# A change to a kernel

A Trainium2 kernel in Tile. Each change is traced through the code before it is run; then its result is given, and at the end why.

## The inputs

From the reference program:

~~~python
D_MODEL = 1024
BATCH = 1
SEQ = 512
DEPTH = 2
N_MIXERS = 2
N_GLA_LAYERS = (DEPTH + 1) // 2
N_SB_LAYERS = DEPTH // 2
D_FF = 2816
EPS = 1e-6
GLA_HEADS = 4
GLA_DK = D_MODEL // 2
GLA_DV = D_MODEL
GLA_HK = GLA_DK // GLA_HEADS
GLA_HV = GLA_DV // GLA_HEADS
GLA_GATE_RANK = 16
GLA_GATE_TAU = 16.0
GLA_CHUNK = 64
GLA_IN_COLS = GLA_DK + GLA_DK + GLA_DV + GLA_DV + GLA_GATE_RANK
SB_HEADS = 16
SB_HD = D_MODEL // SB_HEADS
SB_QBLOCK = 128
SB_IN_COLS = 3 * D_MODEL
kernel_name = "hybrid_gla_stickbreaking_macaron"
_drawn_inputs = setup_inputs
def setup_inputs(seed: int = 0) -> dict:
    key = jax.random.key(seed)
    ks = jax.random.split(key, 24)
    f32 = jnp.float32
    def nrm(k, shape, fan_in, gain=1.0):
        return jax.random.normal(k, shape, f32) * (gain * fan_in ** -0.5)
    def gain(k, shape):
        return 1.0 + 0.02 * jax.random.normal(k, shape, f32)
    return {
        "x": jax.random.normal(ks[0], (BATCH, SEQ, D_MODEL), f32),
        "ffn1_norm": gain(ks[1], (DEPTH, D_MODEL)),
        "ffn1_w_gate": nrm(ks[2], (DEPTH, D_MODEL, D_FF), D_MODEL),
        "ffn1_w_up": nrm(ks[3], (DEPTH, D_MODEL, D_FF), D_MODEL),
        "ffn1_w_down": nrm(ks[4], (DEPTH, D_FF, D_MODEL), D_FF),
        "mix_norm": gain(ks[5], (DEPTH, D_MODEL)),
        "ffn2_norm": gain(ks[6], (DEPTH, D_MODEL)),
        "ffn2_w_gate": nrm(ks[7], (DEPTH, D_MODEL, D_FF), D_MODEL),
        "ffn2_w_up": nrm(ks[8], (DEPTH, D_MODEL, D_FF), D_MODEL),
        "ffn2_w_down": nrm(ks[9], (DEPTH, D_FF, D_MODEL), D_FF),
        "gla_w_in": nrm(ks[10], (N_GLA_LAYERS, D_MODEL, GLA_IN_COLS), D_MODEL),
        "gla_w_gk2": nrm(ks[11], (N_GLA_LAYERS, GLA_GATE_RANK, GLA_DK), GLA_GATE_RANK),
        "gla_b_gk": 0.1 * jax.random.normal(ks[12], (N_GLA_LAYERS, GLA_DK), f32),
        "gla_o_norm": gain(ks[13], (N_GLA_LAYERS, GLA_HV)),
        "gla_w_out": nrm(ks[14], (N_GLA_LAYERS, GLA_DV, D_MODEL), GLA_DV),
        "sb_w_in": nrm(ks[15], (N_SB_LAYERS, D_MODEL, SB_IN_COLS), D_MODEL),
        "sb_w_out": nrm(ks[16], (N_SB_LAYERS, D_MODEL, D_MODEL), D_MODEL),
        "final_norm": gain(ks[17], (D_MODEL,)),
    }
def setup_inputs(seed=0):
    import zlib
    import numpy as np
    out = dict(_drawn_inputs(seed))
    spreads = {}
    factors = {'ffn1_norm': 3.835, 'ffn2_norm': 5.783, 'gla_o_norm': 15.75, 'final_norm': 8.246}
    for name, (base, spread) in spreads.items():
        noise = np.random.default_rng([zlib.crc32(name.encode()), seed]).standard_normal(out[name].shape)
        drawn = base * np.exp(spread * noise) if base else spread * noise
        out[name] = __import__('jax').numpy.asarray(drawn.astype(out[name].dtype))
    for name, factor in factors.items():
        out[name] = (out[name] * factor).astype(out[name].dtype)
    return out
~~~

## The kernel

This version passes the check below. Parts that the changes do not touch are left out, as marked.

~~~python
from contextlib import ExitStack
import numpy as np
import concourse.bass as bass
import concourse.tile as tile
from concourse import mybir
from concourse.masks import make_identity
from concourse._compat import with_exitstack
F32 = mybir.dt.float32
F32R = mybir.dt.float32r
BF16 = mybir.dt.bfloat16
U8 = mybir.dt.uint8
I32 = mybir.dt.int32
AF = mybir.ActivationFunctionType
ALU = mybir.AluOpType
PSUM = bass.MemoryType.PSUM
P = 128
T = 512
D = 1024
KD = D // P
FF = 2816
NT = T // P
EPS = 1e-6
LEVELS = (64, 32, 16, 8, 4, 2, 1)
NEG = -1.0e30
@with_exitstack
def decoder(ctx: ExitStack, tc: tile.TileContext, a: dict, out: bass.AP):
    nc = tc.nc
    cp = ctx.enter_context(tc.tile_pool(name="cp", bufs=1))
    xp = ctx.enter_context(tc.tile_pool(name="xp", bufs=1))
    np_ = ctx.enter_context(tc.tile_pool(name="np", bufs=8))
    wp = ctx.enter_context(tc.tile_pool(name="wp", bufs=4))
    sp = ctx.enter_context(tc.tile_pool(name="sp", bufs=1))
    pp = ctx.enter_context(tc.tile_pool(name="pp", bufs=1, space=PSUM))
# ... lines 34 to 36 left out
    def psum(name, tag=None):
        if tag is None:
            tag = order[turn_[0] % 8]
            turn_[0] += 1
        return pp.tile([P, T], F32, tag=tag, bufs=banks[tag], name=name)
    ident = cp.tile([P, P], F32, name="ident")
    make_identity(nc, ident)
    gT = cp.tile([P, 51], F32, name="gT")
    nc.vector.memset(gT[:, 50:51], 1.0)
    ones = gT[:, 50:51].to_broadcast([P, P])
    xs = [xp.tile([P, T], F32, name=f"x{k}") for k in range(KD)]
    def mm(ps, l, r, first, last):
        st["pe"] = nc.tensor.matmul(ps, l, r, start=first, stop=last).ins
    def two(m):
        return m.rearrange("p (h n) -> p n h", h=2)
    def four(m):
        return m.rearrange("p (h t n) -> p t n h", h=2, t=2)
    def pairs(ps):
        return ps.rearrange("p (n h) -> p n h", h=2)
    def quads(ps):
        return ps.rearrange("p (t n h) -> p t n h", t=2, h=2)
    def back_by(ps, u):
        return ps.rearrange("p (m u) -> p u m", u=u)
    def like(x, u):
        return x.rearrange("p (u m) -> p u m", u=u)
    def mm2(ps, l, r, first, last):
        mm(pairs(ps), l, two(r), first, last)
    def mm3(ps, wh, wl, mh, ml, first, last, o=pairs, m=two):
        ps, mh, ml = o(ps), m(mh), m(ml)
        mm(ps, wh, mh, first, False)
        mm(ps, wl, mh, False, False)
        mm(ps, wh, ml, False, last)
    class Chunk:
        def __init__(self, src, n, m):
            self.src, self.n, self.m, self.t = src, n, m, None
            self.pool = None
            self.few = False
        def load(self):
            if self.t is None:
                if self.pool is not None:
                    self.t = self.pool.tile([P, self.n, self.m], F32, tag="raw0", bufs=4, name="raw0")
                elif self.few:
                    self.t = st["few"].tile([P, self.n, self.m], F32, tag="rawd", bufs=2, name="rawd")
                else:
                    self.t = wp.tile([P, self.n, self.m], F32, tag="raw", bufs=2, name="raw")
                nc.sync.dma_start(self.t, self.src)
            return self.t
    class Entry:
        def __init__(self, units, body):
            self.units, self.body, self.W = units, body, None
        def split(self):
            if self.W is None:
                self.W = []
                for ch, view, n, m in self.units:
# ... lines 91 to 93 left out
                    h, l = (pool.tile([P, n, m], F32R, tag=tag + t, bufs=bufs, name="w" + t) for t in "hl")
# ... lines 95 to 100 left out
        def __init__(self):
            self.q, self.pos, self.cur = [], 0, None
# ... lines 103 to 116 left out
        def step(self, n=1):
            while n > 0:
                if self.cur is None:
                    self.cur = self.start()
                if next(self.cur, self) is self:
                    self.cur = None
                else:
                    n -= 1
        def finish(self):
            if self.cur is not None:
                for _ in self.cur:
                    pass
                self.cur = None
        def entries(self, n):
            self.finish()
            for _ in range(n):
                for _ in self.start():
                    pass
    feed = Feed()
    def cols(w, c0, n):
        return w[:, c0 : c0 + n].rearrange("(k p) c -> p k c", p=P)
    def feat(ch, f, evac, tag=None, defer=None, part=KD // 2, o=pairs, m=two):
        def body(W):
            (wh, wl), = W
            ps = psum("ps_f", tag)
            for ks in (range(0, part), range(part, KD)):
                for k in ks:
                    mm3(ps, wh[:, k], wl[:, k], st["h"][k], st["l"][k], k == 0, k == KD - 1, o, m)
                if ks[-1] == KD - 1:
                    if defer is None:
                        evac(ps)
                    else:
                        defer.append((evac, ps))
                yield
        feed.q.append(Entry([(ch, lambda t: t[:, :, f * P : (f + 1) * P], KD, P)], body))
    def tok(w, c0, evac, tag=None):
        ch = Chunk(cols(w, c0, 256), KD, 256)
        def body(W):
# ... lines 155 to 182 left out
            def done(m, dh=dh, accs=accs):
                k = dh * 4 + m
                x = like(xs[k], 2)
                nc.vector.scalar_tensor_tensor(
                    out=x, in0=back_by(accs[m], 2), scalar=scale, in1=x, op0=ALU.mult, op1=ALU.add
                )
                if nxt is not None:
                    nxt(k)
            def acc(m, dh=dh, accs=accs):
                if m == len(accs):
                    accs.append(psum("ps_b", tags[dh * 4 + m]))
                return accs[m]
            def prod(W, u, kk, m, f, acc=acc):
                wh, wl = W[u]
                s = slice(m * P, (m + 1) * P)
                mm3(acc(m), wh[:, kk, s], wl[:, kk, s], hs[f][0], hs[f][1], f == 0, f == nf - 1)
            if nf == KD and late:
                def body(W, prod=prod, done=done):
                    for ms in ((0, 1), (2, 3)):
                        for f in range(nf - late):
                            for m in ms:
                                prod(W, f // 2, f % 2, m, f)
                            if f % 2:
                                yield
                    for m in range(4):
                        for f in range(nf - late, nf):
                            prod(W, f // 2, f % 2, m, f)
                        done(m)
                        yield
# ... lines 212 to 214 left out
                def body(W, f0=f0, prod=prod, done=done):
                    if f0 + 2 < nf:
                        for kk in range(2):
                            for m in range(4):
                                prod(W, 0, kk, m, f0 + kk)
                            yield
                    else:
                        for m in range(4):
                            for kk in range(2):
                                prod(W, 0, kk, m, f0 + kk)
                            done(m)
                            yield
# ... lines 227 to 255 left out
        def body(W):
            for i in range(NT):
                for dh in range(2):
                    ps = psum("ps_bt")
                    for f in range(nf):
                        wh, wl = W[dh * (nf // 2) + f // 2]
                        hh, hl = (quads(t)[:, i % 2, :, i // 2] for t in hs[f])
                        mm2(ps, hh, wh[:, f % 2], f == 0, False)
                        mm2(ps, hh, wl[:, f % 2], False, False)
                        mm2(ps, hl, wh[:, f % 2], False, f == nf - 1)
                    done(dh, i, ps)
            yield
        feed.q.append(Entry(units, body))
    st = {}
    def sumsq(k):
        if k == 0:
            st["ss"] = sp.tile([P, T], F32, tag="ss", name="ss")
            nc.scalar.activation(st["ss"], xs[k], AF.Square)
        else:
            sq = sp.tile([P, T], F32, tag="sq", name="sq")
            nc.scalar.activation(sq, xs[k], AF.Square)
            nc.vector.tensor_tensor(out=st["ss"], in0=st["ss"], in1=sq, op=ALU.add)
    def prep(k, gi):
        if k == 0:
            st["nh"], st["nl"] = [None] * KD, [None] * KD
        g = gT[:, gi * KD + k : gi * KD + k + 1]
        h = np_.tile([P, T], F32R, tag="xh", name="xh")
        l = np_.tile([P, T], F32R, tag="xl", name="xl")
        nc.scalar.activation(h, xs[k], AF.Copy, scale=g)
        nc.vector.scalar_tensor_tensor(
            out=l, in0=xs[k], scalar=g, in1=h.bitcast(F32), op0=ALU.mult, op1=ALU.subtract
        )
        st["nh"][k], st["nl"][k] = h, l
        sumsq(k)
    def stats_a(tag=None):
        if st["ss"] is None:
            sums = st["sums"]
        else:
            ps = psum("ps_st", tag)
            for i in range(NT):
                mm(ps[:, i : i + 1], st["ss"][:, i * P : (i + 1) * P], ones[:, 0:1], True, True)
            sums = ps[:, 0:NT]
        st["r4"] = rstd(sums, NT)
    def rstd(sums, n, more=None):
        v = sp.tile([P, n], F32, tag="rv", bufs=2, name="rv")
# ... lines 301 to 303 left out
        y = sp.tile([P, n], F32, tag="r4", bufs=2, name="r4")
        q = sp.tile([P, n], F32, tag="rq", bufs=2, name="rq")
# ... lines 306 to 322 left out
        r4 = sp.tile([P, n], F32, tag="r4", bufs=2, name="r4")
        nc.vector.tensor_tensor(out=r4, in0=y, in1=q, op=ALU.mult)
        return r4
    def stats_b(tag=None, turned=False):
        ps = psum("ps_R", tag)
        dgs = sp.tile([P, T], F32, tag="ss", name="dg")
# ... lines 329 to 334 left out
        st["R"] = sp.tile([P, T], F32, tag="sq", name="R")
        nc.vector.tensor_copy(st["R"], ps)
        if turned:
            st["Rq"] = sp.tile([P, T], F32, tag="Rq", name="Rq")
            nc.vector.tensor_copy(quads(st["Rq"]), four(ps))
    def two_halves(between=None, n=2):
        feed.finish()
        g = [feed.start() for _ in range(n)]
        for i in range(3):
            for x in g:
                next(x, None)
            if i == 0 and between is not None:
                between()
    def new_norm():
        st["h"], st["l"] = st["nh"], st["nl"]
    def flush(deferred):
        for evac, ps in deferred:
            evac(ps)
        deferred.clear()
    def exp_ln_tables(after):
        with tc.issue_after(after):
            st["tab"] = nc.scalar.preload_act_table_set("natural_log_exp_and_others").ins
    def act(o, i, fn, **kw):
        with tc.issue_after(st["tab"]):
            st["last"] = nc.scalar.activation(o, i, fn, **kw).ins
    class FFN:
        GROUPS = ((0, 2), (2, 4), (4, 6), (6, 8), (8, 9), (9, 11))
        NORMED, SEVEN = 6, 3
        SEVEN_UP = (2, 3, 4, 5, 6, 7, 8, 9, 10)
        def __init__(self, wg, wu, wd, gi, nxt, first=False, last=False):
            self.gi, self.normed, self.first = gi, False, first
            self.evac_g_, self.evac_u_ = self.evac_g, lambda ps: self.evac_u(ps, 0)
# ... lines 367 to 416 left out
        def seven(self, ch, group=None):
            H = T // 2
            s12, v = [None], {}
            def sums_12(t):
                s = s12[0] = self.tp.tile([P, KD, P], F32, tag="s", bufs=4, name="s12")
                nc.vector.tensor_tensor(out=s[:, 0:4], in0=t[:, 0:4, P:], in1=t[:, 4:8, P:], op=ALU.add)
                nc.vector.tensor_tensor(out=s[:, 4:8], in0=s[:, 0:4], in1=t[:, 0:4, 0:P], op=ALU.subtract)
                return s
            def sums_34(t):
                s = self.tp.tile([P, KD, P], F32, tag="s", bufs=4, name="s34")
                nc.vector.tensor_tensor(out=s[:, 0:4], in0=t[:, 0:4, 0:P], in1=t[:, 0:4, P:], op=ALU.subtract)
                nc.vector.tensor_tensor(out=s[:, 4:8], in0=t[:, 4:8, 0:P], in1=s12[0][:, 4:8], op=ALU.subtract)
                return s
            def prod(o, w, w0, b, first=True):
                for j in range(4):
                    bh, bl = b(j)
                    wh, wl = w[0][:, w0 + j], w[1][:, w0 + j]
                    for n, (l_, r_) in enumerate(((wh, bh), (wl, bh), (wh, bl))):
                        nc.tensor.matmul(
                            pairs(o), l_, r_, start=first and j + n == 0, stop=j == 3 and n == 2, skip_group_check=True
                        )
            def half(k0, c):
                return lambda j: (four(st["h"][k0 + j])[:, c], four(st["l"][k0 + j])[:, c])
            def part(name):
                return self.tp.tile([P, H], F32, tag="c", bufs=2, name=name)
            def add(o, x, y):
                nc.vector.tensor_tensor(out=o, in0=x, in1=y, op=ALU.add)
            def left(o, w):
                if group is None:
                    nc.scalar.activation(o[:, 0:H], w, AF.Silu)
                else:
                    nc.vector.tensor_tensor(out=o[:, 0:H], in0=w, in1=self.gates[0][:, 0:H], op=ALU.mult)
            def rest(o, c):
                if group is None:
                    st["silu"] = nc.scalar.activation(o[:, c:T], o[:, c:T], AF.Silu).ins
                    self.gates.append(o)
                    return
                nc.vector.tensor_tensor(out=o[:, c:T], in0=o[:, c:T], in1=self.gates.pop(0)[:, c:T], op=ALU.mult)
                self.close(o, group)
            def body_1(W):
# ... lines 457 to 459 left out
                v["o"] = self.tp.tile([P, T], F32, tag="t", name="o0")
# ... lines 461 to 474 left out
            def body_2(W):
                s, a22 = W
                q, y = v["q"][:, 0:H], v["z"][:, H:T]
                o0, o1 = v["o"], self.tp.tile([P, T], F32, tag="t", name="o1")
# ... lines 479 to 494 left out
        def t_half(self, i, j):
            h, l = self.ts[2 * j + i // 2]
            c = slice(i % 2 * 256, i % 2 * 256 + 256)
            return two(h[:, c]), two(l[:, c])
        def scaled(self, k):
            t = self.tp.tile([P, T], F32, tag="t", name="xn")
            g = gT[:, self.gi * KD + k : self.gi * KD + k + 1]
            nc.vector.scalar_tensor_tensor(
                out=t, in0=xs[k], scalar=g, in1=st["R"], op0=ALU.mult, op1=ALU.mult
            )
            return t
        def cut(self, h, l, t):
            nc.scalar.copy(h, t)
            nc.vector.tensor_tensor(out=l, in0=t, in1=h.bitcast(F32), op=ALU.subtract)
            return h, l
        def normed_input(self):
            self.n, self.ts = [None] * KD, [None] * KD
            H = T // 2
            def sub(o, p, q):
                nc.vector.tensor_tensor(out=o, in0=p, in1=q, op=ALU.subtract)
            def piece(j):
                x, y = self.scaled(j), self.scaled(j + 4)
                for k, t in ((j, x), (j + 4, y)):
                    h = self.hp.tile([P, T], F32R, tag="nh", bufs=8, name="nh")
                    l = self.hp.tile([P, T], F32R, tag="nl", bufs=8, name="nl")
                    self.n[k] = self.cut(h, l, t)
                ts = self.tp.tile([P, 4, 2, P], F32, tag="s", bufs=4, name="ts")
# ... lines 522 to 530 left out
        def sums(self):
            def piece(i):
                h = np_.tile([P, T], F32R, tag="xh", name="th")
                l = np_.tile([P, T], F32R, tag="xl", name="tl")
                self.ts[i] = self.cut(h, l, self.ts[i].rearrange("p a b c -> p (a b c)"))
            return [lambda i=i: piece(i) for i in range(KD)]
        def evac_g(self, ps):
            t = self.tp.tile([P, T], F32, tag="t", name="t")
            if not self.normed:
                nc.vector.tensor_tensor(out=t, in0=ps, in1=st["Rq"], op=ALU.mult)
            st["silu"] = nc.scalar.activation(t, ps if self.normed else t, AF.Silu).ins
            self.gates.append(t)
        def evac_u(self, ps, group):
            t = self.tp.tile([P, T], F32, tag="t", name="t")
            if not self.normed:
                nc.vector.tensor_tensor(out=t, in0=ps, in1=st["Rq"], op=ALU.mult)
            nc.vector.tensor_tensor(out=t, in0=ps if self.normed else t, in1=self.gates.pop(0), op=ALU.mult)
            self.close(t, group)
        def close(self, t, group):
            h = self.hp.tile([P, T], F32R, tag="hh", name="hh")
            l = self.hp.tile([P, T], F32R, tag="hl", name="hl")
            self.hs[group].append(self.cut(h, l, t))
        def run(self, between=None):
            with tc.tile_pool(name="hp", bufs=8, reuse_waits="tile") as self.hp, tc.tile_pool(
                name="tp", bufs=5, reuse_waits="tile"
            ) as self.tp:
                st["few"] = self.hp
                new_norm()
                if self.first:
                    with tc.manual_schedule():
                        feed.entries(1)
                        stats_b(turned=True)
                        flush(self.defer)
                else:
                    two_halves(stats_a)
                    stats_b(turned=True)
                    flush(self.defer)
                done = feed.pos - self.base
                for job, n in ((self.normed_input, self.NORMED - done), (self.sums, self.sums_by - self.NORMED)):
                    todo = list(job())
                    for i in range(n):
                        for piece in todo[i * len(todo) // n : (i + 1) * len(todo) // n]:
                            piece()
                        feed.entries(1)
                    self.normed = True
                    st["h"], st["l"] = zip(*self.n)
                feed.entries(self.count - self.sums_by)
# ... lines 578 to 583 left out
    class GLA:
        def __init__(self, w_in, w_gk2, b_gk, og, w_out, nxt):
# ... lines 586 to 590 left out
            def qk(h):
                feat(chunks[h // 2], h % 2, lambda ps: self.evac_q(h, ps), "a", self.defer if h < 2 else None)
            def kk(h):
                first = h == 0
                tag, defer = ("z", self.defer) if first else ("a", None)
                feat(chunks[2 + h // 2], h % 2, lambda ps: self.evac_k(h, ps), tag, defer)
            qk(0), qk(1), kk(0), kk(1), qk(2), qk(3), kk(2), kk(3)
# ... lines 598 to 603 left out
        def page(self, name):
            return self.qp.tile([P, T], F32, tag="q", name=name)
        def evac_q(self, h, ps):
            self.q[h] = self.page("q")
            nc.vector.scalar_tensor_tensor(
                out=like(self.q[h], 2),
                in0=back_by(ps, 2),
                scalar=float(P) ** -0.5,
                in1=like(st["R"], 2),
                op0=ALU.mult,
                op1=ALU.mult,
            )
        def evac_k(self, h, ps):
            self.k[h] = self.page("k")
            nc.vector.tensor_tensor(
                out=like(self.k[h], 2), in0=back_by(ps, 2), in1=like(st["R"], 2), op=ALU.mult
            )
        def evac_v(self, c, i, ps):
            nc.scalar.activation(
                like(self.v[i][:, c * 256 : c * 256 + 256], 2),
                back_by(ps, 2),
                AF.Copy,
                scale=st["r4"][:, i : i + 1],
            )
        def evac_g(self, j, ps):
            self.gn[j] = self.gp.tile([P, T], F32, tag="g", name="gn")
            nc.vector.tensor_tensor(
                out=like(self.gn[j], 2), in0=back_by(ps, 2), in1=like(st["R"], 2), op=ALU.mult
            )
            g = self.gn[j]
            t = self.ep.tile([P, T], F32, tag="sg", bufs=2, name="sg")
# ... lines 635 to 640 left out
        def gate_weights(self):
            gr = self.ep.tile([P, KD, 16], F32, tag="gr", bufs=1, name="gr")
            with nc.allow_non_contiguous_dma("gate columns"):
                nc.gpsimd.dma_start(gr, cols(self.w_in, 3072, 16))
            self.gs = gs = self.ep.tile([P, KD, P], F32R, tag="gs", bufs=1, name="gs")
            nc.gpsimd.memset(gs.bitcast(F32), 0.0)
            nc.scalar.copy(gs[:, :, 0:16], gr)
            nc.vector.tensor_tensor(
                out=gs[:, :, 32:48], in0=gr, in1=gs[:, :, 0:16].bitcast(F32), op=ALU.subtract
            )
            w2 = self.gp.tile([P, T], F32, tag="g", name="w2")
# ... lines 652 to 655 left out
            self.w2 = [self.gp.tile([P, T], F32R, tag="g", name="w2" + t) for t in "hl"]
# ... lines 657 to 660 left out
            self.tri = self.ep.tile([P, P], F32, tag="tri", bufs=1, name="tri")
            nc.gpsimd.dma_start(self.tri, a["c_tri"])
            lf = self.ep.tile([P, len(LEVELS) * P // 2], F32, tag="e", name="lf")
            nc.gpsimd.dma_start(lf, a["c_lvl"])
            self.lvl = self.ep.tile([P, len(LEVELS) * P // 2], U8, tag="lvl", bufs=1, name="lvl")
            nc.vector.tensor_copy(self.lvl, lf)
            self.gf = self.gp.tile([P, T], F32, tag="g", name="gf")
            self.ga = self.gp.tile([P, T], F32R, tag="g", name="ga")
            nc.gpsimd.memset(self.ga[32:64].bitcast(F32), 1.0)
        def gate_low(self):
            self.psg = psum("ps_gk", "z")
            for k in range(KD):
                mm(self.psg, self.gs[:, k], st["h"][k], k == 0, False)
                mm(self.psg, self.gs[:, k], st["l"][k], False, k == KD - 1)
        def gate_logits(self):
            g, ga, (wh, wl) = self.gf, self.ga, self.w2
            nc.vector.tensor_tensor(out=g[0:48], in0=self.psg[0:48], in1=st["R"][0:48], op=ALU.mult)
            nc.scalar.copy(ga[0:48], g[0:48])
            nc.vector.tensor_tensor(out=ga[64:112], in0=g[0:48], in1=ga[0:48].bitcast(F32), op=ALU.subtract)
            self.la = []
            for i in range(NT):
                ps = psum("ps_z", "z")
                s = slice(i * P, (i + 1) * P)
                mm(ps, ga[0:112, s], wh[0:112], True, False)
                mm(ps, ga[0:64, s], wl[0:64], False, True)
                t = self.gp.tile([P, T], F32, tag="g", name="la")
                nc.scalar.activation(t, ps, AF.Abs)
                act(t, t, AF.Exp, scale=-1.0)
                act(t, t, AF.Ln, bias=1.0)
                nc.vector.scalar_tensor_tensor(
                    out=t, in0=ps, scalar=0.0, in1=t, op0=ALU.min, op1=ALU.subtract
                )
                self.la.append(t)
        def decay(self, h):
            ps = psum("ps_d", "t")
            for i in range(NT):
                mm(ps[:, i * P : (i + 1) * P], self.la[i][:, h * P : (h + 1) * P], self.tri, True, True)
            self.b[h] = self.page("b")
            nc.vector.tensor_copy(self.b[h], ps)
        def levels(self, h):
            q, k, b = self.q[h], self.k[h], self.b[h]
            H = P // 2
            self.S[h] = S = self.hp.tile([P, NT, P], F32, tag="S", bufs=3, name="S")
            def four(t):
                return t.rearrange("p (n s) -> p n s", n=NT)
            def prepare(B):
                def halves(t):
                    r = t.rearrange("p (n two c) -> p n two c", two=2, c=B)
                    return r[:, :, 0, :], r[:, :, 1, :]
                e = self.ep.tile([P, T], F32, tag="e", name="e")
                (b0, b1), (e0, e1) = halves(b), halves(e)
                ref = b0[:, :, B - 1 : B].to_broadcast([P, T // (2 * B), B])
                nc.vector.tensor_tensor(out=e0, in0=ref, in1=b0, op=ALU.subtract)
                nc.vector.tensor_tensor(out=e1, in0=b1, in1=ref, op=ALU.subtract)
                act(e, e, AF.Exp)
                nc.vector.tensor_tensor(out=e0, in0=e0, in1=halves(k)[0], op=ALU.mult)
                nc.vector.tensor_tensor(out=e1, in0=e1, in1=halves(q)[1], op=ALU.mult)
                return e
            def seconds(t, B):
                return t.rearrange("p (n m two c) -> p n m two c", n=NT, two=2, c=B)[:, :, :, 1, :]
            e = prepare(LEVELS[0])
            ps = psum("ps_S", "z")
            for i in range(NT):
                s = slice(i * P, (i + 1) * P)
                mm(ps[:, s], k[:, s], q[:, s], True, True)
            nc.vector.tensor_tensor(
                out=S, in0=four(ps), in1=ident.unsqueeze(1).to_broadcast([P, NT, P]), op=ALU.mult
            )
            yield
            for li in range(len(LEVELS)):
                e1 = prepare(LEVELS[li + 1]) if li + 1 < len(LEVELS) else None
                yield
                B = LEVELS[li]
                ps = psum("ps_S", "z")[:, 0 : T // 2].rearrange("p (n m c) -> p n m c", n=NT, c=B)
                R = P - B if B >= 32 else P
                for i in range(NT):
                    mm(ps[0:R, i], e[:, i * P : i * P + R], seconds(e, B)[:, i], True, True)
                nc.vector.copy_predicated(
                    out=seconds(S.rearrange("p n s -> p (n s)"), B)[0:R],
                    mask=self.lvl[0:R, li * H : (li + 1) * H]
                    .rearrange("p (m c) -> p m c", c=B)
                    .unsqueeze(1)
                    .to_broadcast([R, NT, H // B, B]),
                    data=ps[0:R],
                )
                e = e1
        def output(self, h):
            q, k, b, v, S = self.q[h], self.k[h], self.b[h], self.v, self.S[h]
# ... lines 749 to 751 left out
            kd = ep.tile([P, T], F32, tag="e", name="kd")
# ... lines 753 to 760 left out
            eb = hp.tile([P, T], F32, tag="eb", name="eb")
            act(eb, b, AF.Exp)
            el = hp.tile([P, NT], F32, tag="el", name="el")
# ... lines 764 to 767 left out
            for i in range(3):
                s = slice(i * P, (i + 1) * P)
                nc.tensor.transpose(ps[:, s], kd[:, s], ident)
            kt = hp.tile([P, n3], F32, tag="kt", name="kt")
            nc.scalar.copy(kt, ps[:, 0:n3])
            yield
            sts = []
            for i in range(3):
                ps = psum("ps_s", "o")
                mm(ps[:, 0:256], kt[:, i * P : (i + 1) * P], v[i][:, h * 256 : h * 256 + 256], True, True)
                s = hp.tile([P, 256], F32, tag="st", bufs=6, name="st")
                if i == 0:
                    nc.vector.tensor_copy(s, ps[:, 0:256])
                else:
                    nc.vector.scalar_tensor_tensor(
                        out=s, in0=sts[-1], scalar=el[:, i : i + 1], in1=ps[:, 0:256], op0=ALU.mult, op1=ALU.add
                    )
                sts.append(s)
                yield
            po = []
            for vb in range(2):
                ps = psum("ps_o", "t")
                c0 = h * 256 + vb * P
                for i in range(NT):
                    s = slice(i * P, (i + 1) * P)
                    mm(ps[:, s], v[i][:, c0 : c0 + P], S[:, i], True, i == 0)
                    if i > 0:
                        mm(ps[:, s], sts[i - 1][:, vb * P : (vb + 1) * P], eb[:, s], False, True)
                po.append(ps)
                t = ep.tile([P, T], F32, tag="e", name="osq")
                nc.scalar.activation(t, ps, AF.Square)
                if vb == 0:
                    sq = t
                else:
                    nc.vector.tensor_tensor(out=sq, in0=sq, in1=t, op=ALU.add)
                yield
            sh, sl = (ep.tile([P, T], F32R, tag="e", name="s" + t) for t in "hl")
# ... lines 805 to 807 left out
            ps = psum("ps_on", "o")
            mm(ps, self.one, sh, True, False)
            mm(ps, self.one, sl, False, True)
            vv = ep.tile([P, T], F32, tag="e", name="vv")
            nc.vector.tensor_scalar(
                out=vv, in0=ps, scalar1=1.0 / 256, scalar2=EPS, op0=ALU.mult, op1=ALU.add
            )
            y = ep.tile([P, T], F32, tag="y", bufs=2, name="y")
            act(y, vv, AF.Ln)
            act(y, y, AF.Exp, scale=-0.5)
            y2 = ep.tile([P, T], F32, tag="y", bufs=2, name="y2")
            nc.scalar.activation(y2, y, AF.Square)
            nc.vector.tensor_tensor(out=vv, in0=vv, in1=y2, op=ALU.mult)
            nc.vector.tensor_scalar(out=vv, in0=vv, scalar1=-0.5, scalar2=1.5, op0=ALU.mult, op1=ALU.add)
            nc.vector.tensor_tensor(out=y, in0=y, in1=vv, op=ALU.mult)
            for vb in range(2):
# ... lines 824 to 830 left out
        def close(self, h):
            for j in (2 * h, 2 * h + 1):
                nc.vector.tensor_tensor(out=self.on[j], in0=self.on[j], in1=self.gn[j], op=ALU.mult)
                hh = self.gp.tile([P, T], F32R, tag="g", name="oh")
                hl = self.qp.tile([P, T], F32R, tag="q", name="ol")
                nc.scalar.copy(hh, self.on[j])
                nc.vector.tensor_tensor(out=hl, in0=self.on[j], in1=hh.bitcast(F32), op=ALU.subtract)
                self.hs.append((hh, hl))
        def run(self):
            with ExitStack() as es:
                self.qp = es.enter_context(tc.tile_pool(name="qp", bufs=12, reuse_waits="tile"))
                self.gp = es.enter_context(tc.tile_pool(name="gp", bufs=8, reuse_waits="tile"))
                vp = es.enter_context(tc.tile_pool(name="vp", bufs=1, reuse_waits="tile"))
                self.hp = es.enter_context(tc.tile_pool(name="hp2", bufs=2, reuse_waits="tile"))
                self.ep = es.enter_context(tc.tile_pool(name="ep", bufs=4, reuse_waits="tile"))
                self.v = [vp.tile([P, D], F32, name=f"v{i}") for i in range(NT)]
# ... lines 847 to 850 left out
                self.one = vp.tile([P, P], F32R, name="one")
# ... lines 852 to 888 left out
    class SB:
        BK = {3: (0, 0), 2: (1, 0), 1: (2, 0), 0: (2, 256)}
        WID = (512, 384, 384)
        TW = (512, 512, 256)
        def __init__(self, w_in, w_out, nxt):
            self.defer, self.qk, self.hs = [], {}, []
            def pair(p):
                d = self.defer if p == 0 else None
                for o, evac in ((0, self.evac_q), (D, self.evac_k)):
                    ch = Chunk(cols(w_in, o + p * P, P), KD, P)
                    feat(ch, 0, lambda ps, evac=evac: evac(p, ps), "a", d)
            def vals(c):
                tok(w_in, 2 * D + c * 256, lambda i, ps: self.evac_v(c, i, ps), "z" if c == 0 else "a")
            pair(0), vals(0), pair(1), pair(2), vals(1), pair(3), pair(4), vals(2)
            pair(5), pair(6), vals(3), pair(7)
            back(w_out, 0, KD, self.hs, 1.0, nxt, late=2, tags=("a", "a", "z", "z", "z", "t", "t", "o"))
        def evac_v(self, c, i, ps):
            nc.scalar.activation(
                like(self.v[i][:, c * 256 : c * 256 + 256], 2),
                back_by(ps, 2),
                AF.Copy,
                scale=st["r4"][:, i : i + 1],
            )
        def evac_q(self, p, ps):
            t = self.qp.tile([P, T], F32, tag="n", bufs=2, name="n")
            nc.vector.scalar_tensor_tensor(
                out=like(t, 2), in0=back_by(ps, 2), scalar=0.125, in1=like(st["R"], 2), op0=ALU.mult, op1=ALU.mult
            )
            for e in range(2):
                own, oth = slice(e * 64, e * 64 + 64), slice(64 - e * 64, 128 - e * 64)
                m = self.qp.tile([P, T], F32R, tag="mq", name="mq")
                nc.scalar.copy(m[own], t[own])
                nc.vector.tensor_tensor(out=m[oth], in0=t[own], in1=m[own].bitcast(F32), op=ALU.subtract)
                self.qk[p, e, "q"] = m
        def evac_k(self, p, ps):
            t = self.qp.tile([P, T], F32, tag="n", bufs=2, name="n")
            nc.vector.tensor_tensor(out=like(t, 2), in0=back_by(ps, 2), in1=like(st["R"], 2), op=ALU.mult)
            for e in range(2):
                own, oth = slice(e * 64, e * 64 + 64), slice(64 - e * 64, 128 - e * 64)
                m = self.qp.tile([P, T], F32R, tag="kh", name="kh")
                l = self.qp.tile([P, T], F32R, tag="kl", name="kl")
                nc.scalar.copy(m[own], t[own])
                nc.vector.tensor_copy(m[oth], t[own])
                nc.vector.tensor_tensor(out=l[own], in0=t[own], in1=m[own].bitcast(F32), op=ALU.subtract)
                nc.vector.tensor_copy(l[oth], l[own].bitcast(F32))
                self.qk[p, e, "k"] = (m, l)
        def weights_log(self, p, e):
            m = self.qk[p, e, "q"]
            kh, kl = self.qk[p, e, "k"]
            self.ys[p, e] = ys = [None] * 3
            for bk, tiles in ((1, (2,)), (2, (1, 0)), (0, (3,))):
                ps = psum("ps_z", "z")
                w = self.WID[bk]
                def add(o_, l_, r_, first, last=False):
                    nc.tensor.matmul(o_, l_, r_, start=first, stop=last, skip_group_check=True)
                for n_, i in enumerate(tiles):
                    c0, n = self.BK[i][1], max(2, i + 1) * P
                    ts_ = slice(i * P, (i + 1) * P)
                    add(ps[:, c0 : c0 + n], m[:, ts_], kh[:, 0:n], n_ == 0)
                    add(ps[:, c0 : c0 + n], m[:, ts_], kl[:, 0:n], False)
                m0 = P if bk == 2 else w - P
                nb = (w - m0) // P
                add(
                    ps[:, m0:w].rearrange("p (n s) -> p n s", n=nb),
                    self.idb,
                    self.negm.unsqueeze(1).to_broadcast([P, nb, P]),
                    False,
                    True,
                )
                r = self.hp.tile([P, w], F32, tag=f"r{bk}", name="r")
                l = self.hp.tile([P, w], F32, tag=f"l{bk}", bufs=1, name="l")
# ... lines 960 to 963 left out
                for i in tiles:
                    c = slice(self.BK[i][1], self.BK[i][1] + (i + 1) * P)
                    nc.vector.tensor_tensor_scan(
# ... lines 967 to 969 left out
                        initial=0.0,
                        op0=ALU.add,
                        op1=ALU.add,
                    )
                nc.vector.tensor_tensor(out=r, in0=ps[:, 0:w], in1=l, op=ALU.subtract)
                ys[bk] = r
                yield
        def weights(self, p, e):
            ys = self.ys.pop((p, e))
            self.wt[p, e] = wt = []
            for bk, blocks in ((0, (0,)), (1, (1, 3)), (2, (2,))):
                ps = psum("ps_T", "t")
                w = self.TW[bk]
                c0 = 0
                for j in blocks:
                    for i in range(j, NT):
                        yb, yc = self.BK[i]
                        nc.tensor.transpose(ps[:, c0 : c0 + P], ys[yb][:, yc + j * P : yc + (j + 1) * P], ident)
                        c0 += P
                t = self.hp.tile([P, w], F32, tag=f"w{bk}", name="wt")
                act(t, ps[:, 0:w], AF.Exp)
                wt.append(t)
                yield
        def values(self, p):
            po = psum("ps_oT", "o")
            for j in range(NT):
                bk, c0 = ((0, 0), (1, 0), (2, 0), (1, 384))[j]
                n = T - j * P
                for e in range(2):
                    c = (2 * p + e) * 64
                    nc.tensor.matmul(
                        po[e * 64 : e * 64 + 64, j * P : T],
                        self.v[j][:, c : c + 64],
                        self.wt[p, e][bk][:, c0 : c0 + n],
                        start=j == 0,
                        stop=j == 3,
                    )
            h = self.op.tile([P, T], F32R, tag="oh", name="oh")
            l = self.op.tile([P, T], F32R, tag="ol", name="ol")
# ... lines 1009 to 1011 left out
        def run(self):
            with ExitStack() as es:
                vp = es.enter_context(tc.tile_pool(name="vp2", bufs=1, reuse_waits="tile"))
                self.op = es.enter_context(tc.tile_pool(name="op", bufs=8, reuse_waits="tile"))
                self.qp = es.enter_context(tc.tile_pool(name="qp2", bufs=4, reuse_waits="tile"))
                self.hp = es.enter_context(tc.tile_pool(name="hp3", bufs=2, reuse_waits="tile"))
                self.v = [vp.tile([P, D], F32, name=f"w{i}") for i in range(NT)]
                self.ys, self.wt = {}, {}
                self.idb = vp.tile([P, P], F32R, name="idb")
                self.negm = vp.tile([P, P], F32R, name="negm")
# ... lines 1022 to 1033 left out
                for s in range(17):
# ... lines 1035 to 1045 left out
                    if s > 0:
# ... lines 1047 to 1051 left out
                        if f == 1:
                            ready = q
                    else:
                        feed.step(n)
                self.values(ready)
# ... lines 1057 to 1059 left out
    def ffn(n, i, gi, nxt, **kw):
        phases.append(FFN(a[f"ffn{n}_w_gate"][i], a[f"ffn{n}_w_up"][i], a[f"ffn{n}_w_down"][i], gi, nxt, **kw))
    xt = {}
    def to_tokens(tp):
        st["tp"] = tp
        fin = st["fin"] = tp.tile([P, D], F32, tag="s", bufs=4, name="fin")
        nc.gpsimd.dma_start(fin, a["final_norm"].partition_broadcast(P))
        for hf in range(2):
            ps = [psum("ps_T") for _ in range(NT)]
            for m in range(4):
                for i in range(NT):
                    nc.tensor.transpose(
                        ps[i][:, m * P : (m + 1) * P], xs[hf * 4 + m][:, i * P : (i + 1) * P], ident
                    )
# ... lines 1074 to 1076 left out
    def last(dh, i, ps):
        x = xt[i, dh]
        nc.vector.scalar_tensor_tensor(
            out=like(x, 2), in0=back_by(ps, 2), scalar=0.5, in1=like(x, 2), op0=ALU.mult, op1=ALU.add
        )
        fin = st["fin"]
        sq = st["sq"][:, 2 * i + dh : 2 * i + dh + 1]
        nc.scalar.activation(ps, x, AF.Square, accum_out=sq)
        rows = out[0, i * P : (i + 1) * P]
        if dh == 0:
            st["xf"] = st["tp"].tile([P, T], F32, tag="s", bufs=4, name="xf")
# ... lines 1088 to 1093 left out
        nc.scalar.dma_start(rows[:, 0:T], st["xf"])
    ffn(1, 0, 0, lambda k: prep(k, 2), first=True)
    phases.append(
        GLA(a["gla_w_in"][0], a["gla_w_gk2"][0], a["gla_b_gk"], gT[:, 48:50], a["gla_w_out"][0], lambda k: prep(k, 4))
# ... lines 1098 to 1104 left out
    with tc.tile_pool(name="ip", bufs=1) as ip, tc.manual_schedule():
# ... lines 1106 to 1108 left out
        gls = [ip.tile([P, P], F32, name=f"gl{n}") for n in range(2)]
        def rows_of(hf):
            for i in range(NT):
                x0[i, hf] = ip.tile([P, T], F32, name=f"x0_{i}_{hf}")
                nc.sync.dma_start(x0[i, hf], a["x"][0, i * P : (i + 1) * P, hf * T : (hf + 1) * T])
        def first_weights(hf):
            s = slice(hf * 4, hf * 4 + 4)
            for c in lead[:2]:
                if hf == 0:
                    c.t = ip.tile([P, KD, P], F32, tag="raw0", bufs=4, name="raw0")
                nc.sync.dma_start(c.t[:, s], c.src[:, s])
        def gains(n, names):
            row = n * 16
            for nm in names:
                r = a[nm].rearrange("l (k p) -> (l k) p", p=P)
                nc.scalar.dma_start(gls[n][row : row + r.shape[0]], r)
                row += r.shape[0]
        filler = ip.tile([P, T], BF16, name="filler")
# ... lines 1127 to 1139 left out
        W = []
        for _ in range(2):
            W.append(tuple(wp.tile([P, KD, P], F32R, tag="w" + t, bufs=4, name="w" + t) for t in "hl"))
# ... lines 1143 to 1145 left out
        sums = [ip.tile([P, NT], F32, name=f"sums{hf}") for hf in range(2)]
        nh, nl = [], []
        def fill(n):
            for _ in range(n):
                mm(idle, filler[:, 0:P], filler, True, True)
        def turn(hf, i, ks):
            for k in ks:
                nc.tensor.transpose(
                    px[k][:, i * P : (i + 1) * P], x0[i, hf][:, (k % 4) * P : (k % 4 + 1) * P], ident
                )
        def square(hf, i):
            junk = ip.tile([P, T], F32, tag="j", bufs=2, name="junk")
            nc.scalar.activation(junk, x0[i, hf], AF.Square, accum_out=sums[hf][:, i : i + 1])
        def high(k):
            nh.append(np_.tile([P, T], F32R, tag="xh", name="xh"))
            nc.scalar.activation(nh[k], px[k], AF.Copy, scale=gT[:, k : k + 1])
        def low(k):
            nl.append(np_.tile([P, T], F32R, tag="xl", name="xl"))
            nc.vector.scalar_tensor_tensor(
                out=nl[k], in0=px[k], scalar=gT[:, k : k + 1], in1=nh[k].bitcast(F32), op0=ALU.mult, op1=ALU.subtract
            )
        def w_high(n, hf):
            s = slice(hf * 4, hf * 4 + 4)
            nc.scalar.copy(W[n][0][:, s], lead[n].t[:, s])
        def w_low(n, hf):
            s = slice(hf * 4, hf * 4 + 4)
            nc.vector.tensor_tensor(
                out=W[n][1][:, s], in0=lead[n].t[:, s], in1=W[n][0][:, s].bitcast(F32), op=ALU.subtract
            )
        def keep(*ks):
            for k in ks:
                if k % 4 < 2:
                    nc.scalar.copy(xs[k], px[k])
                else:
                    nc.vector.tensor_copy(xs[k], px[k])
        def prod(n, k):
            mm3((pg, pu)[n], W[n][0][:, k], W[n][1][:, k], nh[k], nl[k], k == 0, k == KD - 1, quads, four)
# ... lines 1183 to 1185 left out
        ps = psum("ps_g", "t")
# ... lines 1187 to 1233 left out
        ps = psum("ps_g", "z")
# ... lines 1235 to 1237 left out
        st["sums"] = sp.tile([P, NT], F32, tag="rq", bufs=2, name="sums")
# ... lines 1239 to 1247 left out
_INS = [
# ... lines 1249 to 1252 left out
def _constants():
    s, t = np.arange(P)[:, None], np.arange(P)[None, :]
    lv = [((s // (2 * B) == t // (2 * B)) & (s % (2 * B) < B) & (t % (2 * B) >= B)) for B in LEVELS]
    lv = [m[:, np.arange(P) % (2 * B) >= B] for m, B in zip(lv, LEVELS)]
    return {
        "c_tri": np.where(s <= t, 1.0 / 16.0, 0.0).astype(np.float32),
        "c_lvl": np.concatenate(lv, axis=1).astype(np.float32),
        "c_neg": np.where(t >= s, NEG, 0.0).astype(np.float32),
    }
def kernel(**inputs):
# ... lines 1263 to 1268 left out
    for name, v in host.items():
        arrays[f"in_{name}_dram"] = v
        args[name] = nc.dram_tensor(
            f"in_{name}_dram", v.shape, mybir.dt.from_np(v.dtype), kind="ExternalInput"
        ).ap()
    out = nc.dram_tensor("out_0_dram", (1, T, D), F32, kind="ExternalOutput").ap()
# ... lines 1275 to 1279 left out
~~~

## The check

Each version is built for the chip and then run in the instruction-level simulator with its race detector on. The run must end, and the outputs must be finite and agree with the reference within bounds. A version can fail by a data race, a semaphore race, a deadlock, NaN or inf, wrong values, a read of memory that it has not written, or a refusal by the build. The simulator fills memory that was never written with NaN and refuses most reads of bytes that still belong to an earlier tile. Tile gives a tile its slot at its first write; tiles of one tag take their slots in the order in which the code first writes them, while other ready work may be reordered; a deadlock over slots is found when the kernel is built.

## Change 1, to the kernel above

~~~diff
--- before.py
+++ after.py
@@ -670,11 +670,13 @@
         def gate_low(self):
             self.psg = psum("ps_gk", "z")
             for k in range(KD):
-                mm(self.psg, self.gs[:, k], st["h"][k], k == 0, False)
-                mm(self.psg, self.gs[:, k], st["l"][k], False, k == KD - 1)
+                mm2(self.psg, self.gs[:, k], st["h"][k], k == 0, False)
+                mm2(self.psg, self.gs[:, k], st["l"][k], False, k == KD - 1)
         def gate_logits(self):
             g, ga, (wh, wl) = self.gf, self.ga, self.w2
-            nc.vector.tensor_tensor(out=g[0:48], in0=self.psg[0:48], in1=st["R"][0:48], op=ALU.mult)
+            nc.vector.tensor_tensor(
+                out=like(g[0:48], 2), in0=back_by(self.psg[0:48], 2), in1=like(st["R"][0:48], 2), op=ALU.mult
+            )
             nc.scalar.copy(ga[0:48], g[0:48])
             nc.vector.tensor_tensor(out=ga[64:112], in0=g[0:48], in1=ga[0:48].bitcast(F32), op=ALU.subtract)
             self.la = []
@@ -732,9 +734,26 @@
                 yield
                 B = LEVELS[li]
                 ps = psum("ps_S", "z")[:, 0 : T // 2].rearrange("p (n m c) -> p n m c", n=NT, c=B)
-                R = P - B if B >= 32 else P
+                R = P - B
                 for i in range(NT):
-                    mm(ps[0:R, i], e[:, i * P : i * P + R], seconds(e, B)[:, i], True, True)
+                    if B == 32:
+                        for m in (0, 64):
+                            c = i * P + m
+                            nc.tensor.matmul(
+                                ps[m : m + B, i, m // 64],
+                                e[:, c : c + B],
+                                e[:, c + B : c + 2 * B],
+                                start=True,
+                                stop=True,
+                                skip_group_check=True,
+                            )
+                    else:
+                        mm(ps[0:R, i], e[:, i * P : i * P + R], seconds(e, B)[:, i], True, True)
+                if B == 32:
+                    for m in (0, 64):
+                        nc.vector.tensor_copy(S[m : m + B, :, m + B : m + 2 * B], ps[m : m + B, :, m // 64])
+                    e = e1
+                    continue
                 nc.vector.copy_predicated(
                     out=seconds(S.rearrange("p n s -> p (n s)"), B)[0:R],
                     mask=self.lvl[0:R, li * H : (li + 1) * H]
@@ -922,7 +941,12 @@
                 self.qk[p, e, "q"] = m
         def evac_k(self, p, ps):
             t = self.qp.tile([P, T], F32, tag="n", bufs=2, name="n")
-            nc.vector.tensor_tensor(out=like(t, 2), in0=back_by(ps, 2), in1=like(st["R"], 2), op=ALU.mult)
+            nc.vector.tensor_tensor(
+                out=t.rearrange("p (e h m) -> p e h m", e=2, h=2),
+                in0=ps.rearrange("p (m e h) -> p e h m", e=2, h=2),
+                in1=st["R"].rearrange("p (h m e) -> p e h m", h=2, e=2),
+                op=ALU.mult,
+            )
             for e in range(2):
                 own, oth = slice(e * 64, e * 64 + 64), slice(64 - e * 64, 128 - e * 64)
                 m = self.qp.tile([P, T], F32R, tag="kh", name="kh")
@@ -944,8 +968,9 @@
                 for n_, i in enumerate(tiles):
                     c0, n = self.BK[i][1], max(2, i + 1) * P
                     ts_ = slice(i * P, (i + 1) * P)
-                    add(ps[:, c0 : c0 + n], m[:, ts_], kh[:, 0:n], n_ == 0)
-                    add(ps[:, c0 : c0 + n], m[:, ts_], kl[:, 0:n], False)
+                    o_ = pairs(ps[:, c0 : c0 + n])
+                    add(o_, m[:, ts_], two(kh)[:, 0 : n // 2], n_ == 0)
+                    add(o_, m[:, ts_], two(kl)[:, 0 : n // 2], False)
                 m0 = P if bk == 2 else w - P
                 nb = (w - m0) // P
                 add(
~~~

### Trace

1. The hunks.
- `gate_low`: `mm` becomes `mm2`; the output `psg` (tag "z") is addressed through `pairs`, the moving `st["h"][k]`, `st["l"][k]` through `two`.
- `gate_logits`: `psg[0:48]` is read through `back_by(.., 2)`, `g` and `st["R"]` through `like(.., 2)`.
- `levels`: `R = P - B` at all seven levels, so 112, 120, 124, 126, 127 rows for B = 16..1. B == 32 gets two 32×32×32-output matmuls per tile and two `tensor_copy` into `S`.
- SB `evac_k`: `t` is written in a new column order; `ps` and `st["R"]` get 4-D views.
- `weights_log`: score outputs through `pairs`, keys through `two(kh)[:, 0 : n // 2]`.

2. Is the gate permutation undone? `pairs(ps)` [n, h] is column 2n+h; `two(m)` [n, h] is column h·256+n. So `psg` column 2n+h holds token h·256+n. `back_by(ps, 2)` [u, m] is column 2m+u, token u·256+m. `like(g, 2)` [u, m] is column u·256+m, and the same for `R`. Token 300: u=1, m=44, PSUM column 89, written from moving column 300. `g` comes out in token order. All 512 columns are written from k == 0 with `first`, on 128 partitions (`gs[:, k]` is [P, P]). One PSUM input, fp32 SBUF output. The gate values are unchanged.

3. Does R = P − B drop a row that the mask selects? The mask needs `s % (2 * B) < B`. Rows 128−B..127 have s % 2B ≥ B, for B=16: rows 112..127 give 16..31; for B=1: row 127 gives 1. Their mask is zero, so `S` keeps what `in1=ident` put there, as the predicated copy left it before. B=64 keeps R=64. Writes `ps[0:R, i]` and reads `data=ps[0:R]`, `mask=self.lvl[0:R, ..]`, `out=..[0:R]` all cover the same rows and start at partition 0. No unwritten PSUM row is read. The stationary `e[:, i*P : i*P+R]` is F32 with 112 to 127 columns; i=3, B=1 gives columns 384..510, inside 512. On legality, the Trainium skill, "TensorE: Matmul & The Clock Gate", requires the output to start at partition 0/32/64/96, which holds; on odd column counts the Trainium skill does not say. R=127 stays a small doubt for the build.

4. B == 32, indices. `ps` is [P, n=4, m=2, c=32], column n·64+m·32+c. For i=0, m=0: c=0, stationary `e[:, 0:32]` (first half, `e0`, multiplied by k), moving `e[:, 32:64]` (second half, `e1`, multiplied by q), output partitions 0..31, columns 0..31. For i=0, m=64: `e[:, 64:96]`, `e[:, 96:128]`, partitions 64..95, columns 32..63. For i=3, m=64: c=448, `e[:, 448:480]`, `e[:, 480:512]`, columns 224..255. Contraction is over all 128 partitions, so there is one row tile; column tiles start at 0 and 64.

5. Do the eight `start=True` matmuls in one bank spoil each other? The Trainium skill, "PSUM — Partial Sum Buffer", states that the first flag clears bits, not data, over the bank and the written quadrants. Every matmul here is start and stop at once, nothing accumulates, and earlier blocks keep their data. Its warning concerns different row tiles; these differ only in column tile.

6. The copies. The old mask for B=32 is one where s//64 == t//64, s%64 < 32, t%64 ≥ 32: rows 0..31 × columns 32..63 and rows 64..95 × columns 96..127, both full blocks. New: `S[0:32, :, 32:64]` from `ps[0:32, :, 0]`, and `S[64:96, :, 96:128]` from `ps[64:96, :, 1]`, shapes [32, 4, 32] on both sides, same start partition. Exactly the written blocks are read. `continue` skips only the `copy_predicated`; `e = e1` is kept and the `yield` sits at the top of the loop, so the number of yields is the same. A later "z" tile that takes this tile's slot waits for these two readers through Tile. Neighbours on VectorE: the copies have one PSUM input and add no pair of SBUF inputs in different quadrants.

7. SB `evac_k`. `feat` with default `o=pairs, m=two` leaves token (c%2)·256 + c//2 in PSUM column c. The view `"p (m e h) -> p e h m"` is column c = 4m+2e+h, m of size 128, so c%2 = h, c//2 = 2m+e, token h·256+2m+e. `R` through `"p (h m e) -> p e h m"` is column h·256+2m+e, the same token. `t` position is e·256+h·128+m. With j = h·128+m the token is 2j+e. So `t` holds even tokens in 0..255 and odd tokens in 256..511. Token 301: e=1, j=150, h=1, m=22; c=91, which holds 256+45=301; position 406. Three free dimensions, all steps inside the row; all 512 columns of `t` are written. The later copies to `kh`, `kl` keep columns and only move partitions.

8. `weights_log`. `two(kh)` [n', h'] is position h'·256+n', token 2n'+h'. `pairs(ps[:, c0:c0+n])` [n', h'] is column c0+2n'+h'. Column c0+x therefore holds key token x, for x < n: natural order, as before. The output is contiguous; only the moving operand strides. Trips:
- bk=1, i=2: c0=0, n=384, `two(kh)[:, 0:192]`.
- bk=2, i=1: c0=0, n=256, 128 pairs, start; i=0: c0=256, n=256, columns 256..511, no start.
- bk=0, i=3: n=512, 256 pairs.
For i=0 the bits of columns 256..511 were cleared by the first matmul's start and not set since, so the `kh` product overwrites and `kl` adds. The mask matmul for bk=2 covers columns 128..383, all written. Bytes of `kh`, `kl` read lie within the fully written tiles, F32R as before, innermost count 2.

9. Does anything else read the reordered keys? `self.qk[p, e, "k"]` is read in the printed lines only by `weights_log`. `evac_q` is untouched and `m[:, ts_]` stays in token order. Part of `weights_log` and SB `run` is left out; the printed lines round them use `r`, `l`, `ps`, whose order is unchanged. GLA `evac_k` is a separate method, not in the diff.

10. Space and slots: no new tile, tag or pool; "z" is taken once per level as before. Tile generates the semaphores for the new copies.

11. Weighing. All three permutations invert by count, the dropped rows carry zero mask, and no read touches unwritten PSUM. The riskiest new access is `ps[64:96, :, 1]`, closed by the matmul output `ps[m : m + B, i, m // 64]` for every i. The remaining risk is a build refusal of the 127-column stationary or of the 32-wide column tiles, possible but not shown by any printed line. The forecast is a pass.

Verdict before the run: it passes the check (chance of passing: 82 in 100).

### Result

The version passed the check. It also gave the right result on a Trainium2 chip.

## Why change 1 passed

A near version read memory that it had not written, or went out of bounds:

~~~text
RuntimeError: Attempt to read data for psum tensor ps_S_4116 (id: 139) accessed memory that's potentially conflicting with
  - ps_z_3972 (line 41, id: 130)
~~~

From that version to this one:

~~~diff
--- before.py
+++ after.py
@@ -750,4 +750,9 @@
                     else:
                         mm(ps[0:R, i], e[:, i * P : i * P + R], seconds(e, B)[:, i], True, True)
+                if B == 32:
+                    for m in (0, 64):
+                        nc.vector.tensor_copy(S[m : m + B, :, m + B : m + 2 * B], ps[m : m + B, :, m // 64])
+                    e = e1
+                    continue
                 nc.vector.copy_predicated(
                     out=seconds(S.rearrange("p n s -> p (n s)"), B)[0:R],
~~~

The easiest place to break is the B == 32 level of `levels`. The new matmuls write only `ps[m : m + B, i, m // 64]`. That is partitions 0..31 of block 0 and partitions 64..95 of block 1, 32 columns each, per tile i. The old reader, `copy_predicated` with `data=ps[0:R]` and R = 128 − 32 = 96, covers rows 0..95 of both blocks: 96 × 256 = 24576 elements, of which 8 × 32 × 32 = 8192 are written.

The near version ran that reader. The rule comes from the check and the message: the simulator refuses most reads of bytes that still belong to an earlier tile. `ps_S_4116` read bytes of `ps_z_3972`, an earlier tile of tag "z", likely from GLA `gate_logits`. The message does not name the instruction, but the diff adds only, for B == 32, the two `tensor_copy`, `e = e1` and `continue`. The copies read `ps[m : m + B, :, m // 64]`, exactly the written blocks, which are the blocks where the mask is one, and `continue` skips the wide read. At the other levels the same `copy_predicated` is protected by `mm(ps[0:R, i], ..)`, which writes every row and column it reads.

The mask is zero on the unwritten rows and blocks, so the near version may be harmless on a chip; no chip run of it is shown.

The trace in hindsight. Steps 4 and 6 decided it: they matched the written blocks to the blocks that the copies read and noted that `continue` skips `copy_predicated`. One detail is false: step 1 calls the matmuls of B == 32 "32×32×32-output", but each output is 32×32 and the contraction runs over all 128 partitions, as step 4 says. Nothing in the verdict rested on it. The pass in the check and the right result on the chip settle both doubts of steps 3 and 11, the 127-column stationary and the 32-wide column tiles. Step 9 rested on left-out lines of `weights_log` and SB `run`, and said so. Step 10's claim about slots rested on the bank counts in left-out lines only through the unchanged use of "z".

To carry over. When a change narrows a matmul to write only some partitions or column blocks of a PSUM tile, list every reader of that tile and check that its rows and columns lie inside the written blocks. A masked copy still reads its whole `data` operand in the simulator, whatever the mask selects.
